# A change to a kernel

A Trainium2 kernel in Tile. Each change is traced through the code before it is run; then its result is given, and at the end why.

## The inputs

From the reference program:

~~~python
D_MODEL = 1024
BATCH = 1
SEQ = 256
DEPTH = 2
MEM_LEN = 256
DA_HEADS = 8
DA_HEAD_DIM = 64
DA_V_DIM = 2 * DA_HEAD_DIM
DA_WIDTH = DA_HEADS * DA_V_DIM
QK_WIDTH = DA_HEADS * 2 * DA_HEAD_DIM
LAMBDA_INIT_SCALE = 0.1
CONV_WIDTH = 512
CONV_K = 3
MEM_HEADS = 4
MEM_HEAD_DIM = 128
MEM_WIDTH = MEM_HEADS * MEM_HEAD_DIM
N_BRANCH = 3
ROPE_THETA = 10000.0
Q_BLOCK = 128
N_EXPERTS = 16
N_GROUPS = 4
EXPERTS_PER_GROUP = N_EXPERTS // N_GROUPS
TOP_K = 2
D_FF_EXPERT = 512
EXPERT_BLOCK = 128
LN_EPS = 1e-5
RMS_EPS = 1e-5
DEEPNORM_ALPHA = (2 * DEPTH) ** 0.25
DEEPNORM_BETA = (8 * DEPTH) ** -0.25
IN_SIZES = (QK_WIDTH, QK_WIDTH, DA_WIDTH, CONV_WIDTH, CONV_WIDTH, CONV_WIDTH, MEM_WIDTH, N_BRANCH * D_MODEL)
IN_COLS = sum(IN_SIZES)
IN_SPLITS = tuple(sum(IN_SIZES[:i + 1]) for i in range(len(IN_SIZES) - 1))
kernel_name = 'hybrid_diffattn_shortconv_memxattn_grouped_moe'
~~~

The reference program's inputs, by name, type and shape:

~~~text
x: float32 [1, 256, 1024]
mem: float32 [1, 256, 1024]
positions: int32 [1, 256]
w_in: float32 [2, 1024, 8192]
lambda_q1: float32 [2, 64]
lambda_k1: float32 [2, 64]
lambda_q2: float32 [2, 64]
lambda_k2: float32 [2, 64]
diff_subln_g: float32 [2, 128]
conv_w: float32 [2, 3, 512]
w_mem_kv: float32 [2, 1024, 1024]
w_br_attn: float32 [2, 1024, 1024]
w_br_conv: float32 [2, 512, 1024]
w_br_mem: float32 [2, 512, 1024]
w_out: float32 [2, 1024, 1024]
ln1_g: float32 [2, 1024]
ln1_b: float32 [2, 1024]
ln2_g: float32 [2, 1024]
ln2_b: float32 [2, 1024]
w_router: float32 [1024, 16]
router_bias: float32 [16]
w_exp_gate: float32 [2, 16, 1024, 512]
w_exp_up: float32 [2, 16, 1024, 512]
w_exp_down: float32 [2, 16, 512, 1024]
~~~

## The kernel

This version passes the check below.

~~~python
import math
from contextlib import ExitStack
import numpy as np
import concourse.bass as bass
import concourse.tile as tile
from concourse import mybir
from concourse.bass import ds
from concourse._compat import with_exitstack
F32 = mybir.dt.float32
F32R = mybir.dt.float32r
BF = mybir.dt.bfloat16
I32 = mybir.dt.int32
AF = mybir.ActivationFunctionType
OP = mybir.AluOpType
AX = mybir.AxisListType
PE = mybir.EngineType.PE
D = 1024
S = 256
DEPTH = 2
H = 8
KD = D // 128
E = 16
EG = 4
CAP = 64
FF = 512
ALPHA = (2 * DEPTH) ** 0.25
EPS = 1e-5
NEG = -1.0e30
TWO_PI = 2.0 * math.pi
C1 = 6.28125
C2 = float(np.float32(math.floor((TWO_PI - C1) * 2 ** 20) / 2 ** 20))
C3 = float(np.float32(TWO_PI - C1 - C2))
MAGIC = 12582912.0
RAW_BUFS = 9
HL_BUFS = 3
S_BUFS = 20
L_BUFS = 7
@with_exitstack
def trunk(ctx: ExitStack, tc: tile.TileContext, x, mem, positions, w_in, lq1, lk1, lq2, lk2, subln, conv_w,
          w_kv, w_ba, w_bc, w_bm, w_out, ln1_g, ln1_b, ln2_g, ln2_b, w_router, r_bias, w_eg, w_eu, w_ed,
          cst, out):
    nc = tc.nc
    const = ctx.enter_context(tc.tile_pool(name="const", bufs=1))
    sb = ctx.enter_context(tc.tile_pool(name="sb", bufs=1))
    ps = ctx.enter_context(tc.tile_pool(name="ps", bufs=1, space=bass.MemoryType.PSUM))
    ctx.enter_context(tc.manual_schedule(engines={PE}))
    def bank(shape, tag="g", dtype=F32):
        return ps.tile(shape, dtype, name="ps_" + tag, tag=tag, bufs=4)
    def big(shape, dtype, name):
        return sb.tile(shape, dtype, name=name, tag="L", bufs=L_BUFS)
    def small(shape, dtype, name):
        return sb.tile(shape, dtype, name=name, tag="S", bufs=S_BUFS)
    def row_bcast(src, n):
        return bass.AP(tensor=src.tensor, offset=src.offset, ap=[[0, 128], [1, n]])
    def ws(w, c0):
        return [((slice(0, 8),), w[:, c0:c0 + 256].rearrange("(k p) n -> p k n", p=128))], (8, 256)
    def mv(w, r0, c0):
        return [((slice(0, 4),), w[r0:r0 + 512, c0:c0 + 512].rearrange("(k p) n -> p k n", p=128))], (4, 512)
    def rows(w, r0):
        return [((slice(0, 2),), w[r0:r0 + 256, :].rearrange("(k p) n -> p k n", p=128))], (2, 1024)
    plan = []
    def plan_mem(l):
        plan.extend([ws(w_kv[l], 0), ws(w_kv[l], 256), mv(w_kv[l], 0, 512), mv(w_kv[l], 512, 512)])
    for l in range(DEPTH):
        wi = w_in[l]
        plan_mem(l)
        for p in range(4):
            plan += [ws(wi, p * 256), ws(wi, 1024 + p * 256)]
            if p % 2 == 0:
                c = 2048 + (p // 2) * 512
                plan += [mv(wi, 0, c), mv(wi, 512, c)]
        plan += [ws(wi, 4608), ws(wi, 4864)]
        for j in range(2):
            plan += [ws(wi, 4096 + j * 256), ws(wi, 3584 + j * 256), ws(wi, 3072 + j * 256)]
        for j in range(4):
            c = j * 256
            plan += [ws(wi, 5120 + i * 1024 + c) for i in range(3)]
            if 0 < j < 3:
                plan.append(rows(w_out[l], c - 256))
            plan.append(ws(w_ba[l], c))
            plan.append(([((slice(0, 4),), w_bc[l][:, c:c + 256].rearrange("(k p) n -> p k n", p=128)),
                          ((slice(4, 8),), w_bm[l][:, c:c + 256].rearrange("(k p) n -> p k n", p=128))],
                         (8, 256)))
        plan += [rows(w_out[l], 512), rows(w_out[l], 768)]
        plan += [mv(w_eg[l][0], 0, 0), mv(w_eg[l][0], 512, 0)]
        for e in range(E):
            plan += [mv(w_eu[l][e], 0, 0), mv(w_eu[l][e], 512, 0)]
            if e + 1 < E:
                plan += [mv(w_eg[l][e + 1], 0, 0), mv(w_eg[l][e + 1], 512, 0)]
            plan += [mv(w_ed[l][e], 0, 0), mv(w_ed[l][e], 0, 512)]
    raws = {}
    state = {"fetched": 0, "taken": 0}
    def fetch():
        i = state["fetched"]
        if i >= len(plan):
            return
        state["fetched"] = i + 1
        parts, (a, b) = plan[i]
        t = sb.tile([128, a, b], F32, name="raw", tag="raw", bufs=RAW_BUFS)
        for (sl,), src in parts:
            nc.sync.dma_start(t[:, sl, :], src)
        raws[i] = t
    def take(plain=False):
        i = state["taken"]
        state["taken"] = i + 1
        raw = raws.pop(i)
        a, b = plan[i][1]
        res = []
        for h in range(2):
            if (a, b) == (8, 256):
                src, shape = raw[:, :, h * 128:(h + 1) * 128], [128, 8, 128]
            else:
                src, shape = raw[:, h * (a // 2):(h + 1) * (a // 2), :], [128, a // 2, b]
                if plain and h:
                    res.append(src)
                    continue
            hi = sb.tile(shape, F32R, name="hi", tag="hi", bufs=HL_BUFS)
            lo = sb.tile(shape, F32R, name="lo", tag="lo", bufs=HL_BUFS)
            nc.scalar.activation(hi, src, AF.Copy)
            nc.vector.tensor_tensor(lo, src, hi.bitcast(F32), op=OP.subtract)
            res.append((hi, lo))
        fetch()
        return res
    def split(hi, lo, src, scale=None):
        if scale is None:
            nc.scalar.activation(hi, src, AF.Copy)
            nc.vector.tensor_tensor(lo, src, hi.bitcast(F32), op=OP.subtract)
        else:
            nc.scalar.activation(hi, src, AF.Copy, scale=scale)
            nc.vector.scalar_tensor_tensor(lo, src, scale, hi.bitcast(F32), op0=OP.mult, op1=OP.subtract)
    mm = nc.tensor.matmul
    def ws_block(dst, w, act, k0=0, n=8):
        (wh, wl), (ah, al) = w, act
        for k in range(n):
            mm(dst, wh[:, k0 + k, :], ah[:, k, :], start=(k == 0), stop=False)
            mm(dst, wh[:, k0 + k, :], al[:, k, :], start=False, stop=False)
        for k in range(n):
            mm(dst, wl[:, k0 + k, :], ah[:, k, :], start=False, stop=(k == n - 1))
    jp = const.tile([128, 128], I32, name="jp")
    nc.gpsimd.iota(jp, pattern=[[1, 128]], base=0, channel_multiplier=-1)
    mts = {}
    def load_mem(l, eng):
        mt = big([128, 2, D], F32, "mt")
        for t in range(2):
            eng.dma_start(mt[:, t, :], mem[0, t * 128:(t + 1) * 128, :])
        mts[l] = mt
    load_mem(0, nc.sync)
    fetch()
    fetch()
    xt = big([128, 2, D], F32, "xt")
    for t in range(2):
        nc.sync.dma_start(xt[:, t, :], x[0, t * 128:(t + 1) * 128, :])
    while state["fetched"] < RAW_BUFS:
        fetch()
    posi = small([128, S], I32, "posi")
    nc.scalar.dma_start(posi, row_bcast(positions[0], S))
    cc = const.tile([128, 2], F32, name="cc")
    nc.scalar.dma_start(cc, cst)
    lamv = []
    for i, a in enumerate((lq1, lk1, lq2, lk2)):
        t = small([128, DEPTH, 64], F32, f"lam{i}")
        nc.gpsimd.dma_start(t.rearrange("p a b -> p (a b)"), row_bcast(a, DEPTH * 64))
        lamv.append(t)
    subg = const.tile([128, DEPTH], F32, name="subg")
    nc.gpsimd.dma_start(subg, subln.rearrange("l p -> p l"))
    cw = const.tile([128, DEPTH, 3, 4], F32, name="cw")
    for l in range(DEPTH):
        for i in range(3):
            nc.gpsimd.dma_start(cw[:, l, i, :], conv_w[l][i].rearrange("(b p) -> p b", p=128))
    wr_raw = small([128, KD, E], F32, "wr_raw")
    nc.gpsimd.dma_start(wr_raw, w_router.rearrange("(k p) e -> p k e", p=128))
    rb = const.tile([128, E], F32, name="rb")
    nc.gpsimd.dma_start(rb, row_bcast(r_bias, E))
    gcol = const.tile([128, 2, DEPTH, KD], F32, name="gcol")
    for l in range(DEPTH):
        nc.gpsimd.dma_start(gcol[:, 0, l, :], ln1_g[l].rearrange("(k p) -> p k", p=128))
        nc.gpsimd.dma_start(gcol[:, 1, l, :], ln1_b[l].rearrange("(k p) -> p k", p=128))
    i64 = const.tile([128, CAP], F32, name="i64")
    nc.gpsimd.iota(i64, pattern=[[1, CAP]], base=1, channel_multiplier=0, allow_small_or_imprecise_dtypes=True)
    dec16 = const.tile([128, E], F32, name="dec16")
    nc.gpsimd.iota(dec16, pattern=[[-1, E]], base=E, channel_multiplier=0, allow_small_or_imprecise_dtypes=True)
    ident = const.tile([128, 128], F32, name="ident")
    nc.vector.tensor_scalar(ident, jp, 0.0, None, op0=OP.is_equal)
    identb = const.tile([128, 128], BF, name="identb")
    nc.vector.tensor_copy(identb, ident)
    before = const.tile([128, 128], BF, name="before")
    nc.vector.tensor_scalar(before, jp, 0.0, None, op0=OP.is_gt)
    cmask = const.tile([128, 128], F32, name="cmask")
    nc.vector.tensor_scalar(cmask, jp, 0.0, NEG, op0=OP.is_gt, op1=OP.mult)
    onesb = const.tile([128, 128], BF, name="onesb")
    nc.vector.memset(onesb, 1.0)
    mhalf = const.tile([128, 4], F32, name="mhalf")
    nc.gpsimd.memset(mhalf, -0.5)
    cmask2 = cmask[:, None, :].to_broadcast([128, 2, 128])
    def transposed(src):
        th, tl = big([128, KD, S], F32R, "th"), big([128, KD, S], F32R, "tl")
        for k in range(0, KD, 2):
            b = bank([128, 2, S])
            for a in range(2):
                for t in range(2):
                    nc.tensor.transpose(b[:, a, t * 128:(t + 1) * 128],
                                        src[:, t, (k + a) * 128:(k + a + 1) * 128], ident)
            split(th[:, k:k + 2, :], tl[:, k:k + 2, :], b)
        return th, tl
    def gain_shift(g, b):
        gb = big([128, 2, D], F32, "gb")
        nc.gpsimd.dma_start(gb[:, 0, :], row_bcast(g, D))
        nc.gpsimd.dma_start(gb[:, 1, :], row_bcast(b, D))
        return gb
    def rsqrt(v):
        nc.gpsimd.tensor_scalar(v, v, EPS, None, op0=OP.add)
        nc.gpsimd.tensor_tensor(v, v, mhalf[:, 0:1], op=OP.pow)
    def transposed_plain(src):
        th = big([128, KD, S], F32, "rT")
        for k in range(0, KD, 2):
            b = bank([128, 2, S])
            for a in range(2):
                for t in range(2):
                    nc.tensor.transpose(b[:, a, t * 128:(t + 1) * 128],
                                        src[:, t, (k + a) * 128:(k + a + 1) * 128], ident)
            nc.scalar.activation(th[:, k:k + 2, :], b, AF.Copy)
        return th
    def residual(xt, accs):
        sm = sb.tile([128, 2, 2], F32, name="rsum", bufs=2)
        nm = sb.tile([128, 2], F32, name="nmean", bufs=2)
        rstd = sb.tile([128, 2], F32, name="rstd", bufs=2)
        for t in range(2):
            for c in range(2):
                v = xt[:, t, c * 512:(c + 1) * 512]
                nc.vector.scalar_tensor_tensor(v, v, ALPHA, accs[t][c], op0=OP.mult, op1=OP.add,
                                               accum_out=sm[:, t, c:c + 1])
            nc.vector.tensor_scalar(nm[:, t:t + 1], sm[:, t, 0:1], sm[:, t, 1:2], -1.0 / D,
                                    op0=OP.add, op1=OP.mult)
            for c in range(2):
                v = xt[:, t, c * 512:(c + 1) * 512]
                nc.scalar.activation(v, v, AF.Identity, bias=nm[:, t:t + 1])
        for t in range(2):
            sq = small([128, D], BF, "sqx")
            nc.scalar.activation(sq, xt[:, t, :], AF.Square, scale=1.0 / 32, accum_out=rstd[:, t:t + 1])
            rsqrt(rstd[:, t:t + 1])
        return rstd
    def normalise(dst, src, rstd, gb, t):
        nc.vector.scalar_tensor_tensor(dst[:, t, :], src[:, t, :], rstd[:, t:t + 1], gb[:, 0, :],
                                       op0=OP.mult, op1=OP.mult)
        nc.vector.tensor_add(dst[:, t, :], dst[:, t, :], gb[:, 1, :])
    def layer_norm(xt, accs, gb):
        st = sb.tile([128, 2, 2, 6], F32, name="st")
        mvt = sb.tile([128, 2, 2], F32, name="mvt")
        for t in range(2):
            for c in range(2):
                v = xt[:, t, c * 512:(c + 1) * 512]
                nc.vector.scalar_tensor_tensor(v, v, ALPHA, accs[t][c], op0=OP.mult, op1=OP.add)
                nc.vector.bn_stats(st[:, t, c, :], v)
            nc.vector.bn_aggr(mvt[:, t, :], st[:, t])
            rsqrt(mvt[:, t, 1:2])
        for t in range(2):
            v = xt[:, t, :]
            nc.vector.scalar_tensor_tensor(v, v, mvt[:, t, 0:1], gb[:, 0, :], op0=OP.subtract, op1=OP.mult)
            nc.vector.scalar_tensor_tensor(v, v, mvt[:, t, 1:2], gb[:, 1, :], op0=OP.mult, op1=OP.add)
    kv = {}
    def mem_units(l):
        act = mT.pop(l)
        km = [small([128, 2, S], F32, "km") for _ in range(2)]
        vm = [small([128, 512], F32, "vm") for _ in range(2)]
        kv[l] = km, vm
        for j in range(2):
            b = bank([128, 2, S])
            w = take()
            for i in range(2):
                ws_block(b[:, i, :], w[i], act)
                yield 2600
            nc.scalar.activation(km[j], b, AF.Copy)
        yield from mv_units(act, vm)
    def mv_units(act, dsts):
        ah, al = act
        b = [bank([128, 512]) for _ in range(2)]
        for i in range(2):
            w = take()
            for h in range(2):
                wh, wl = w[h]
                for a, ww in ((ah, wh), (al, wh), (ah, wl)):
                    for kk in range(2):
                        k = 4 * i + 2 * h + kk
                        for t in range(2):
                            mm(b[t], a[:, k, t * 128:(t + 1) * 128], ww[:, kk, :],
                               start=(k == 0 and a is ah and ww is wh),
                               stop=(k == KD - 1 and ww is wl))
                yield 2600
        for t in range(2):
            nc.scalar.activation(dsts[t], b[t], AF.Copy)
    mT = {0: transposed(mts.pop(0))}
    for _ in mem_units(0):
        pass
    xT = transposed(xt)
    posf = small([128, S], F32, "posf")
    nc.vector.tensor_copy(posf, posi)
    ang = small([128, S], F32, "ang")
    nc.vector.tensor_scalar(ang, posf, cc[:, 0:1], None, op0=OP.mult)
    rope = {}
    for name, quarter in (("sin", 0.0), ("cos", 0.25)):
        n = small([128, S], F32, "n")
        nc.vector.tensor_scalar(n, ang, 1.0 / TWO_PI, quarter, op0=OP.mult, op1=OP.add)
        nc.vector.tensor_scalar(n, n, MAGIC, None, op0=OP.add)
        nc.vector.tensor_scalar(n, n, MAGIC, None, op0=OP.subtract)
        r = small([128, S], F32, "r")
        nc.vector.scalar_tensor_tensor(r, n, -C1, ang, op0=OP.mult, op1=OP.add)
        nc.vector.scalar_tensor_tensor(r, n, -C2, r, op0=OP.mult, op1=OP.add)
        nc.vector.scalar_tensor_tensor(r, n, -C3, r, op0=OP.mult, op1=OP.add)
        if quarter:
            nc.vector.tensor_scalar(r, r, math.pi / 2, None, op0=OP.add)
        nc.vector.tensor_scalar(n, r, math.pi, -TWO_PI, op0=OP.is_gt, op1=OP.mult)
        nc.vector.tensor_add(r, r, n)
        nc.vector.tensor_scalar(n, r, -math.pi, TWO_PI, op0=OP.is_lt, op1=OP.mult)
        nc.vector.tensor_add(r, r, n)
        nc.vector.tensor_scalar(r, r, 3.1415925, -3.1415925, op0=OP.min, op1=OP.max)
        tab = const.tile([128, S], F32, name=name)
        if quarter:
            nc.scalar.activation(tab, r, AF.Sin)
        else:
            nc.scalar.activation(tab, r, AF.Sin, scale=cc[:, 1:2])
        rope[name] = tab
    cosb = rope["cos"][:, None, :].to_broadcast([128, 2, S])
    sinb = rope["sin"][:, None, :].to_broadcast([128, 2, S])
    lsum = const.tile([128, 2, DEPTH], F32, name="lsum")
    for i in range(2):
        pr = small([128, DEPTH, 64], F32, "pr")
        nc.vector.tensor_mul(pr, lamv[2 * i], lamv[2 * i + 1])
        nc.vector.tensor_reduce(lsum[:, i, :], pr, axis=AX.X, op=OP.add)
    lexp = const.tile([128, 2, DEPTH], F32, name="lexp")
    nc.scalar.activation(lexp, lsum, AF.Exp)
    nlam = const.tile([128, DEPTH], F32, name="nlam")
    nc.vector.tensor_sub(nlam, lexp[:, 1, :], lexp[:, 0, :])
    subs = const.tile([128, DEPTH], F32, name="subs")
    for l in range(DEPTH):
        lam_init = 0.8 - 0.6 * math.exp(-0.3 * l)
        nc.vector.tensor_scalar(nlam[:, l:l + 1], nlam[:, l:l + 1], -lam_init, None, op0=OP.add)
        nc.vector.tensor_scalar(subs[:, l:l + 1], subg[:, l:l + 1], 1.0 - lam_init, None, op0=OP.mult)
    wr, bw = [], []
    def router_consts():
        ones = small([128, 128], F32, "ones")
        nc.gpsimd.memset(ones, 1.0)
        for l in range(DEPTH):
            w, wb = const.tile([128, KD, 32], F32, name=f"wr{l}"), small([128, KD, E], F32, "wb")
            nc.gpsimd.memset(w, 0.0)
            nc.vector.tensor_mul(w[:, :, 0:E], wr_raw, gcol[:, 0, l, :, None].to_broadcast([128, KD, E]))
            nc.vector.tensor_mul(wb, wr_raw, gcol[:, 1, l, :, None].to_broadcast([128, KD, E]))
            wr.append(w)
            b = bank([128, E])
            for k in range(KD):
                mm(b, ones, wb[:, k, :], start=(k == 0), stop=(k == KD - 1))
            t = const.tile([128, E], F32, name=f"bw{l}")
            nc.vector.tensor_add(t, b, rb)
            bw.append(t)
    def proj(l, xT, qk, vt, br, late2):
        def one():
            b = bank([128, 2, S])
            w = take()
            for i in range(2):
                ws_block(b[:, i, :], w[i], xT)
                yield 2600
            return b
        for p in range(4):
            for nm in ("q", "k"):
                b = yield from one()
                sw = small([128, 2, S], F32, "sw")
                for o in (0, 64):
                    nc.scalar.activation(sw[o:o + 32], b[o + 32:o + 64], AF.Copy)
                    nc.scalar.activation(sw[o + 32:o + 64], b[o:o + 32], AF.Copy)
                r = small([128, 2, S], F32, nm)
                nc.vector.tensor_mul(r, b, cosb)
                nc.vector.tensor_mul(sw, sw, sinb)
                nc.vector.tensor_add(r, r, sw)
                qk[p, nm] = r
            if p % 2 == 0:
                c = (p // 2) * 512
                yield from mv_units(xT, [vt[:, t, c:c + 512] for t in range(2)])
        qm = [small([128, 2, S], F32, "qm") for _ in range(2)]
        for j in range(2):
            b = yield from one()
            nc.scalar.activation(qm[j], b, AF.Copy)
        br["qm"] = qm
        for j in range(2):
            b = yield from one()
            cu = small([128, 2, S], F32, "cu")
            nc.scalar.activation(cu, b, AF.Copy)
            b = yield from one()
            z = small([128, 2, S], F32, "z")
            nc.vector.tensor_mul(z, b, cu)
            y = small([128, 2, S], F32, "y")
            for i in range(2):
                c = [cw[:, l, tap, 2 * j + i:2 * j + i + 1] for tap in range(3)]
                nc.vector.tensor_scalar(y[:, i, :], z[:, i, :], c[2], None, op0=OP.mult)
                for sh, w in ((1, c[1]), (2, c[0])):
                    nc.vector.scalar_tensor_tensor(y[:, i, sh:], z[:, i, :S - sh], w, y[:, i, sh:],
                                                   op0=OP.mult, op1=OP.add)
            b = yield from one()
            nc.vector.tensor_mul(y, b, y)
            late2()
            ych, ycl = br["c"]
            split(ych[:, 2 * j:2 * j + 2, :], ycl[:, 2 * j:2 * j + 2, :], y)
    def softmax_parts(b, width, scale, n=2):
        st = sb.tile([128, 3, 2], F32, name="smm", bufs=4)
        nc.vector.tensor_reduce(st[:, 0, :n], b, axis=AX.X, op=OP.max)
        nc.vector.tensor_scalar(st[:, 0, :n], st[:, 0, :n], -scale, None, op0=OP.mult)
        p = small([128, n, width], F32, "p")
        for c in range(n):
            nc.scalar.activation(p[:, c, :], b[:, c, :], AF.Exp, scale=scale, bias=st[:, 0, c:c + 1],
                                 accum_out=st[:, 1, c:c + 1])
        nc.vector.reciprocal(st[:, 2, :n], st[:, 1, :n])
        return p, st[:, 2, :]
    def attention(l, p, qk, vt, yT, fill):
        q, k = qk.pop((p, "q")), qk.pop((p, "k"))
        probs = {}
        segs = ((0, 128), (128, 384))
        for h in range(2):
            st = sb.tile([128, 3, 2, 2], F32, name="sm", bufs=4)
            bs = [bank([128, 384], "acc") for _ in range(2)]
            for qb in range(2):
                for c in range(2):
                    r = slice(64 * c, 64 * c + 64)
                    mm(bs[c][:, segs[qb][0]:segs[qb][1]], q[r, h, qb * 128:(qb + 1) * 128],
                       k[r, h, 0:128 * (qb + 1)], start=True, stop=True)
            pr = []
            for c in range(2):
                d = bs[c].rearrange("p (a b) -> p a b", b=128)[:, 0:3:2, :]
                nc.vector.tensor_add(d, d, cmask2)
                for qb in range(2):
                    nc.vector.tensor_reduce(st[:, 0, c, qb:qb + 1], bs[c][:, segs[qb][0]:segs[qb][1]],
                                            axis=AX.X, op=OP.max)
            nc.vector.tensor_scalar(st[:, 0], st[:, 0], -0.125, None, op0=OP.mult)
            for c in range(2):
                e = small([128, 384], F32, "p")
                for qb in range(2):
                    sl = slice(*segs[qb])
                    nc.scalar.activation(e[:, sl], bs[c][:, sl], AF.Exp, scale=0.125,
                                         bias=st[:, 0, c, qb:qb + 1], accum_out=st[:, 1, c, qb:qb + 1])
                pr.append(e)
            nc.vector.reciprocal(st[:, 2], st[:, 1])
            nc.vector.tensor_scalar(st[:, 2, 1], st[:, 2, 1], nlam[:, l:l + 1], None, op0=OP.mult)
            for qb in range(2):
                sl = slice(*segs[qb])
                nc.vector.tensor_scalar(pr[1][:, sl], pr[1][:, sl], st[:, 2, 1, qb:qb + 1], None, op0=OP.mult)
                nc.vector.scalar_tensor_tensor(pr[0][:, sl], pr[0][:, sl], st[:, 2, 0, qb:qb + 1], pr[1][:, sl],
                                               op0=OP.mult, op1=OP.add)
            probs[h] = pr[0]
        fill(6000)
        aT = []
        for h in range(2):
            b = bank([128, 3, 128], "acc")
            for i in range(3):
                nc.tensor.transpose(b[:, i, :], probs[h][:, i * 128:(i + 1) * 128], ident)
            a = small([128, 3, 128], F32, "aT")
            nc.scalar.activation(a, b, AF.Copy)
            aT.append(a)
        fill(2600)
        o = bank([128, 2, 2, 128], "acc")
        for h in range(2):
            c = (2 * p + h) * 128
            a = aT[h]
            mm(o[:, h, 0, :], a[:, 0, :], vt[:, 0, c:c + 128], start=True, stop=True)
            mm(o[:, h, 1, :], a[:, 1, :], vt[:, 0, c:c + 128], start=True, stop=False)
            mm(o[:, h, 1, :], a[:, 2, :], vt[:, 1, c:c + 128], start=False, stop=True)
        sq = small([128, 128], F32, "sq")
        ss = sb.tile([128, 2, 2], F32, name="ss", bufs=2)
        for h in range(2):
            for qb in range(2):
                nc.scalar.activation(sq, o[:, h, qb, :], AF.Square, scale=128.0 ** -0.5,
                                     accum_out=ss[:, h, qb:qb + 1])
        ss4 = ss.rearrange("p a b -> p (a b)")
        nc.gpsimd.tensor_scalar(ss4, ss4, EPS, None, op0=OP.add)
        nc.gpsimd.tensor_tensor(ss4, ss4, mhalf, op=OP.pow)
        on = small([128, 2, 2, 128], F32, "on")
        nc.vector.tensor_mul(on, o, ss[:, :, :, None].to_broadcast([128, 2, 2, 128]))
        fill(2600)
        b = bank([128, 2, S], "acc")
        for h in range(2):
            for qb in range(2):
                nc.tensor.transpose(b[:, h, qb * 128:(qb + 1) * 128], on[:, h, qb, :], ident)
        split(yT[0][:, 2 * p:2 * p + 2, :], yT[1][:, 2 * p:2 * p + 2, :], b, subs[:, l:l + 1])
    def mem_attention(l, br, fill, late2):
        km, vm = kv.pop(l)
        qm = br["qm"]
        for h0 in (0, 2):
            probs = []
            for h in (h0, h0 + 1):
                b = bank([128, 2, S], "acc")
                for qb in range(2):
                    mm(b[:, qb, :], qm[h // 2][:, h % 2, qb * 128:(qb + 1) * 128], km[h // 2][:, h % 2, :], start=True, stop=True)
                pr, rc = softmax_parts(b, S, 128.0 ** -0.5)
                for qb in range(2):
                    nc.vector.tensor_scalar(pr[:, qb, :], pr[:, qb, :], rc[:, qb:qb + 1], None, op0=OP.mult)
                probs.append(pr)
            fill(5200)
            pT = []
            for i in range(2):
                b = bank([128, 2, S], "acc")
                for qb in range(2):
                    for m in range(2):
                        nc.tensor.transpose(b[:, m, qb * 128:(qb + 1) * 128],
                                            probs[i][:, qb, m * 128:(m + 1) * 128], ident)
                a = small([128, 2, S], F32, "pT")
                nc.scalar.activation(a, b, AF.Copy)
                pT.append(a)
            fill(2600)
            b = bank([128, 2, S], "acc")
            for i in range(2):
                h = h0 + i
                for m in range(2):
                    mm(b[:, i, :], vm[m][:, h * 128:(h + 1) * 128], pT[i][:, m, :], start=(m == 0), stop=(m == 1))
            late2()
            ymh, yml = br["m"]
            split(ymh[:, h0:h0 + 2, :], yml[:, h0:h0 + 2, :], b)
    def mixers(l, xT):
        qk, br = {}, {}
        vt = big([128, 2, D], F32, "vt")
        yT = []
        def late():
            yT.extend([big([128, KD, S], F32R, "yh"), big([128, KD, S], F32R, "yl")])
        def late2():
            if "c" in br:
                return
            ch, cl = big([128, KD, S], F32R, "ch"), big([128, KD, S], F32R, "cl")
            br["c"] = ch[:, 0:4, :], cl[:, 0:4, :]
            br["m"] = ch[:, 4:8, :], cl[:, 4:8, :]
        gen = proj(l, xT, qk, vt, br, late2)
        def fill(ns):
            while ns > 0:
                try:
                    ns -= next(gen)
                except StopIteration:
                    return
        for p in range(4):
            while (p, "k") not in qk or (p % 2 == 0 and p // 2 not in br):
                try:
                    next(gen)
                except StopIteration:
                    break
                if p % 2 == 0 and state["taken"] >= state["v_end"][l][p // 2]:
                    br[p // 2] = True
            if p == 0:
                late()
            if p == 1 and l == 0:
                router_consts()
            attention(l, p, qk, vt, yT, fill)
        while "qm" not in br:
            next(gen)
        mem_attention(l, br, fill, late2)
        for _ in gen:
            pass
        acc = None
        def out_proj(j, m):
            nonlocal acc
            if acc is None:
                acc = [[bank([128, 512], "acc") for _ in range(2)] for _ in range(2)]
            w = take()
            def one(i, a, ww, t):
                for c in range(2):
                    mm(acc[t][c], a[:, i, t * 128:(t + 1) * 128], ww[:, 0, c * 512:(c + 1) * 512],
                       start=(j == 0 and i == 0 and a is m[0] and ww is w[i][0]),
                       stop=(j == 3 and i == 1 and ww is w[i][1]))
            steps = [(i, a, ww) for i in range(2) for a, ww in ((m[0], w[i][0]), (m[1], w[i][0]), (m[0], w[i][1]))]
            if j < 3:
                for st in steps:
                    for t in range(2):
                        one(*st, t)
            else:
                for t in range(2):
                    for st in steps:
                        one(*st, t)
        ms = []
        for j in range(4):
            tg = []
            for i in range(3):
                b = bank([128, 2, S])
                w = take()
                for h in range(2):
                    ws_block(b[:, h, :], w[h], xT)
                t = small([128, 2, S], F32, "tg")
                nc.scalar.activation(t, b, AF.Tanh, scale=0.5)
                tg.append(t)
            if 0 < j < 3:
                out_proj(j - 1, ms[j - 1])
            prods = [bank([128, 2, S])]
            w = take()
            for h in range(2):
                ws_block(prods[0][:, h, :], w[h], yT)
            w = take()
            for i, k0 in ((0, 0), (1, 4)):
                b = bank([128, 2, S])
                for h in range(2):
                    ws_block(b[:, h, :], w[h], br["c" if i == 0 else "m"], k0, 4)
                prods.append(b)
            for i in range(3):
                nc.vector.scalar_tensor_tensor(tg[i], tg[i], 1.0, prods[i], op0=OP.add, op1=OP.mult)
                if i:
                    nc.vector.tensor_add(tg[0], tg[0], tg[i])
            mh = small([128, 2, S], F32R, "mh")
            ml = small([128, 2, S], F32R, "ml")
            split(mh, ml, tg[0], 0.5)
            ms.append((mh, ml))
        out_proj(2, ms[2])
        out_proj(3, ms[3])
        return acc
    state["v_end"] = {}
    base = 0
    for l in range(DEPTH):
        state["v_end"][l] = [base + 8, base + 14]
        base += 4 + 8 + 4 + 2 + 6 + 24 + 6 * E
    def route(l, rT, rstd):
        def rt(shape, name, dtype=F32):
            return sb.tile(shape, dtype, name=name)
        b = bank([32, S])
        for k in range(KD):
            mm(b, wr[l][:, k, :], rT[:, k, :], start=(k == 0), stop=(k == KD - 1))
        lt = small([32, S], F32, "lt")
        nc.scalar.activation(lt, b, AF.Copy)
        b2 = bank([128, 2, 32])
        for t in range(2):
            nc.tensor.transpose(b2[:, t, :], lt[:, t * 128:(t + 1) * 128], ident[0:32, 0:32])
        sh = [128, 2, E]
        v = nc.vector
        lg, l2, key, asb, gw = rt(sh, "lg"), rt(sh, "l2"), rt(sh, "key"), rt(sh, "asb", BF), rt(sh, "gw")
        og = rt([128, 2, 4], "og")
        mx = rt([128, 6, 2], "mx")
        col = lambda i, t: mx[:, i, t:t + 1]
        T = range(2)
        for t in T:
            v.scalar_tensor_tensor(lg[:, t], b2[:, t, 0:E], rstd[:, t:t + 1], bw[l], op0=OP.mult, op1=OP.add)
        oh = [rt(sh, f"oh{i}") for i in range(2)]
        def first_of_max(src, i, dst):
            v.tensor_reduce(mx[:, i, :], src, axis=AX.X, op=OP.max)
            for t in T:
                v.scalar_tensor_tensor(key[:, t], src[:, t], col(i, t), dec16, op0=OP.is_equal, op1=OP.mult)
            v.tensor_reduce(mx[:, 2 + i, :], key, axis=AX.X, op=OP.max)
            for t in T:
                v.tensor_scalar(dst[:, t], key[:, t], col(2 + i, t), None, op0=OP.is_equal)
        first_of_max(lg, 0, oh[0])
        v.tensor_reduce(og.rearrange("p t g -> p (t g)"), oh[0].rearrange("p t (g e) -> p (t g) e", g=4),
                        axis=AX.X, op=OP.max)
        v.scalar_tensor_tensor(l2, oh[0], NEG, lg, op0=OP.mult, op1=OP.add)
        v.tensor_scalar(og, og, 1.0, -NEG, op0=OP.subtract, op1=OP.mult)
        v.tensor_tensor(l2.rearrange("p t (g e) -> p (t g) e", g=4), l2.rearrange("p t (g e) -> p (t g) e", g=4),
                        og.rearrange("p t g -> p (t g)")[:, :, None].to_broadcast([128, 8, 4]), op=OP.add)
        first_of_max(l2, 1, oh[1])
        v.tensor_add(asb, oh[0], oh[1])
        b = bank([128, 3, E])
        mm(b[:, 0, :], before, asb[:, 0, :], start=True, stop=True)
        mm(b[:, 1, :], onesb, asb[:, 0, :], start=True, stop=False)
        mm(b[:, 1, :], before, asb[:, 1, :], start=False, stop=True)
        mm(b[:, 2, :], onesb, asb[:, 0, :], start=True, stop=False)
        mm(b[:, 2, :], onesb, asb[:, 1, :], start=False, stop=True)
        slot = rt(sh, "slot")
        v.scalar_tensor_tensor(slot, b[:, 0:2, :], 1.0, asb, op0=OP.add, op1=OP.mult)
        cnti = rt([128, 1], "cnti", I32)
        v.tensor_reduce(cnti, b[:, 2, :], axis=AX.X, op=OP.max)
        w2, w1 = mx[:, 4, :], mx[:, 5, :]
        v.tensor_sub(w2, mx[:, 1, :], mx[:, 0, :])
        nc.scalar.activation(w2, w2, AF.Exp)
        v.tensor_scalar(w1, w2, 1.0, None, op0=OP.add)
        v.reciprocal(w1, w1)
        v.tensor_mul(w2, w2, w1)
        for t in T:
            v.tensor_scalar(gw[:, t], oh[0][:, t], col(5, t), None, op0=OP.mult)
            v.scalar_tensor_tensor(gw[:, t], oh[1][:, t], col(4, t), gw[:, t], op0=OP.mult, op1=OP.add)
        gx = rt(sh, "gx")
        v.scalar_tensor_tensor(gx, slot, CAP + 0.5, gw, op0=OP.is_ge, op1=OP.mult)
        v.tensor_scalar(gx, gx, 1.0 / ALPHA, None, op0=OP.mult)
        gp = rt([128, 2, E, 3], "gp", BF)
        rem = rt(sh, "rem")
        v.tensor_copy(gp[:, :, :, 0], gw)
        v.tensor_sub(rem, gw, gp[:, :, :, 0])
        v.tensor_copy(gp[:, :, :, 1], rem)
        v.tensor_sub(rem, rem, gp[:, :, :, 1])
        v.tensor_copy(gp[:, :, :, 2], rem)
        return slot, gx, gp, cnti
    def overflow(l, xt, gx):
        xf = big([128, KD, S], F32, "xf")
        for k in range(0, KD, 2):
            b = bank([128, 2, S])
            for a in range(2):
                for t in range(2):
                    nc.tensor.transpose(b[:, a, t * 128:(t + 1) * 128],
                                        xt[:, t, (k + a) * 128:(k + a + 1) * 128], ident)
            nc.vector.tensor_copy(xf[:, k:k + 2, :], b)
        with tc.For_i(0, E, 1) as e:
            pr = []
            for w in (w_eg[l], w_eu[l]):
                b = [bank([128, FF]) for _ in range(2)]
                for k in range(KD):
                    wt = small([128, FF], F32, "wt")
                    nc.sync.dma_start(wt, w[ds(e, 1), k * 128:(k + 1) * 128, :].rearrange("o p n -> p (o n)"))
                    for t in range(2):
                        mm(b[t], xf[:, k, t * 128:(t + 1) * 128], wt, start=(k == 0), stop=(k == KD - 1))
                pr.append(b)
            hT = big([128, 4, S], F32, "hTx")
            for t in range(2):
                hx = small([128, FF], F32, "hx")
                nc.scalar.activation(hx, pr[0][t], AF.Silu)
                nc.vector.tensor_mul(hx, pr[1][t], hx)
                b = bank([128, 4, 128], "acc")
                for f in range(4):
                    nc.tensor.transpose(b[:, f, :], hx[:, f * 128:(f + 1) * 128], ident)
                nc.vector.tensor_copy(hT[:, :, t * 128:(t + 1) * 128], b)
            for c in range(2):
                b = [bank([128, 512], "acc") for _ in range(2)]
                for f in range(4):
                    wt = small([128, 512], F32, "wt")
                    nc.sync.dma_start(wt, w_ed[l][ds(e, 1), f * 128:(f + 1) * 128, c * 512:(c + 1) * 512]
                                      .rearrange("o p n -> p (o n)"))
                    for t in range(2):
                        mm(b[t], hT[:, f, t * 128:(t + 1) * 128], wt, start=(f == 0), stop=(f == 3))
                for t in range(2):
                    v = xt[:, t, c * 512:(c + 1) * 512]
                    nc.vector.scalar_tensor_tensor(v, b[t], gx[:, t, ds(e, 1)], v, op0=OP.mult, op1=OP.add)
    def moe(l, xt, rT, rstd, gb):
        slot, gx, gp, cnti = route(l, rT, rstd)
        src, xt = xt, big([128, 2, D], F32, "xt")
        xh, xl = big([128, 2, D], F32R, "xh"), big([128, 2, D], F32R, "xl")
        for t in range(2):
            normalise(xt, src, rstd, gb, t)
            split(xh[:, t, :], xl[:, t, :], xt[:, t, :])
        most = nc.values_load(cnti[0:1, 0:1], min_val=0, max_val=S)
        with tc.If(most > CAP):
            overflow(l, xt, gx)
        PF, PD, XG, CT, GS = {}, {}, {}, {}, {}
        def places(g):
            pf = small([128, 2, EG, CAP], F32R, "pf")
            nc.vector.tensor_tensor(pf, i64[:, None, None, :].to_broadcast([128, 2, EG, CAP]),
                                    slot[:, :, g * EG:(g + 1) * EG, None].to_broadcast([128, 2, EG, CAP]),
                                    op=OP.is_equal)
            PF[g] = pf
        def gather(g):
            h = [big([128, 4, EG, 2 * CAP], F32R, f"xg{i}") for i in range(2)]
            h.append(small([128, 2, EG, CAP], F32, "xgf"))
            XG[g] = h
            pf = PF[g]
            for k in range(KD):
                yield
                b = bank([128, 2, EG, CAP])
                for i, xs in enumerate((xh, xl)):
                    full = k >= KD - 2
                    for t in range(2):
                        mm(b[:, 0 if full else i], xs[:, t, k * 128:(k + 1) * 128], pf[:, t],
                           start=(t == 0 and not (full and i)), stop=(t == 1 and not (full and not i)))
                if full:
                    src, dst = b[:, 0], h[2][:, k - KD + 2]
                else:
                    src, dst = b, h[k // 4][:, k % 4].rearrange("p e (h s) -> p h e s", h=2)
                if g == 0 and k % 2:
                    nc.vector.tensor_copy(dst, src)
                else:
                    nc.scalar.activation(dst, src, AF.Copy)
        def scatter_maps(g):
            pd = small([128, 2 * EG, 2, CAP], BF, "pd")
            nc.scalar.activation(pd, PF[g].bitcast(F32).rearrange("p t e s -> p (t e) s")[:, :, None, :]
                                 .to_broadcast([128, 2 * EG, 2, CAP]), AF.Copy)
            yield
            b = bank([128, EG, 4])
            for e in range(EG):
                for t in range(2):
                    mm(b[:, e, 0:3], pd[:, t * EG + e], gp[:, t, g * EG + e, :], start=(t == 0), stop=(t == 1))
            gs = sb.tile([128, EG], F32, name="gs", bufs=2)
            nc.vector.tensor_reduce(gs, b[:, :, 0:3], axis=AX.X, op=OP.add)
            GS[g] = gs
            CT[g] = [small([128, 2, S], F32R, "ct") for _ in range(2)]
            for e in range(0, EG, 2):
                yield
                b = bank([128, 2, S])
                for i in range(2):
                    for t in range(2):
                        mm(b[:, i, t * 128:(t + 1) * 128], pd[:, t * EG + e + i], identb, start=True, stop=True)
                nc.scalar.activation(CT[g][e // 2], b, AF.Copy)
        def group(g):
            places(g)
            yield from gather(g)
            yield from scatter_maps(g)
            yield
        prep = group(0)
        for _ in range(KD + 1):
            next(prep)
        acc = [[bank([128, 512], "acc") for _ in range(2)] for _ in range(2)]
        def up(e, mid=None):
            b = bank([128, FF])
            xg = XG[e // EG]
            w0 = take()
            w1 = take(plain=True)
            for n, w in enumerate((w0[0], w0[1], w1[0])):
                if n == 2:
                    for kk in range(2):
                        mm(b[0:CAP], xg[2][:, kk, e % EG, :], w1[1][:, kk, :], start=False, stop=False)
                    if mid is not None:
                        mid()
                for ww in w:
                    for kk in range(2):
                        mm(b, xg[n // 2][:, 2 * (n % 2) + kk, e % EG, :], ww[:, kk, :],
                           start=(n == 0 and kk == 0 and ww is w[0]), stop=(n == 2 and kk == 1 and ww is w[1]))
            r = small([CAP, FF], F32, "up")
            nc.scalar.activation(r, b[CAP:128], AF.Copy)
            nc.vector.tensor_tensor(r, b[0:CAP], r, op=OP.add)
            return r
        def hidden(gate, upv):
            b = bank([128, 4, CAP])
            for f in range(4):
                nc.tensor.transpose(b[:, f, :], gate[:, f * 128:(f + 1) * 128], ident[0:CAP, 0:CAP])
            h = small([128, 4, 2 * CAP], F32R, "hT")
            split(h[:, :, 0:CAP], h[:, :, CAP:], b)
            return h
        def down(e, h):
            ys = []
            for c in range(2):
                b = bank([128, 512])
                w = take()
                for i in range(2):
                    for ww in w[i]:
                        for kk in range(2):
                            f = 2 * i + kk
                            mm(b, h[:, f, :], ww[:, kk, :], start=(f == 0 and ww is w[i][0]),
                               stop=(f == 3 and ww is w[i][1]))
                yh, yl = small([128, 512], F32R, "yh"), small([128, 512], F32R, "yl")
                split(yh, yl, b, GS[e // EG][:, e % EG:e % EG + 1])
                ys.append((yh, yl))
            return ys
        def combine(e, ys):
            ct = CT[e // EG][e % EG // 2]
            for t in range(2):
                for c in range(2):
                    for i in range(2):
                        mm(acc[t][c], ct[:, e % 2, t * 128:(t + 1) * 128], ys[c][i],
                           start=(e == 0 and i == 0), stop=(e == E - 1 and i == 1))
        g_cur = up(0)
        for _ in prep:
            pass
        nc.scalar.activation(g_cur, g_cur, AF.Silu)
        pend = None
        for e in range(E):
            u = up(e)
            nc.vector.tensor_mul(g_cur, g_cur, u)
            hid, h = g_cur, []
            if e % EG == 0 and e // EG + 1 < E // EG:
                prep = group(e // EG + 1)
            if e % EG < 3:
                for _ in range(4):
                    next(prep, None)
            if e == E - 4 and l + 1 < DEPTH:
                load_mem(l + 1, nc.gpsimd)
            if e == E - 2 and l + 1 < DEPTH:
                mT[l + 1] = transposed(mts.pop(l + 1))
            if e + 1 < E:
                g_cur = up(e + 1, lambda: h.append(hidden(hid, None)))
                nc.scalar.activation(g_cur, g_cur, AF.Silu)
            else:
                h.append(hidden(hid, None))
            if pend is not None:
                combine(*pend)
            pend = e, down(e, h[0])
        combine(*pend)
        return xt, acc
    for l in range(DEPTH):
        acc = mixers(l, xT)
        gb = gain_shift(ln1_g[l], ln1_b[l])
        rstd = residual(xt, acc)
        rT = transposed_plain(xt)
        xt, acc = moe(l, xt, rT, rstd, gb)
        layer_norm(xt, acc, gain_shift(ln2_g[l], ln2_b[l]))
        if l + 1 < DEPTH:
            units = mem_units(l + 1)
            ns = 0
            while ns < 10000:
                ns += next(units)
            xT = transposed(xt)
            for _ in units:
                pass
        else:
            for t in range(2):
                nc.sync.dma_start(out[0, t * 128:(t + 1) * 128, :], xt[:, t, :])
_INS = ['x', 'mem', 'positions', 'w_in', 'lambda_q1', 'lambda_k1', 'lambda_q2', 'lambda_k2', 'diff_subln_g',
        'conv_w', 'w_mem_kv', 'w_br_attn', 'w_br_conv', 'w_br_mem', 'w_out', 'ln1_g', 'ln1_b', 'ln2_g', 'ln2_b',
        'w_router', 'router_bias', 'w_exp_gate', 'w_exp_up', 'w_exp_down']
def _consts():
    inv = (10000.0 ** (-np.arange(0, 64, 2, dtype=np.float64) / 64)).astype(np.float32)
    sign = np.where((np.arange(128) // 32) % 2 == 0, -1.0, 1.0).astype(np.float32)
    return np.stack([np.tile(inv, 4), sign], axis=1)
def kernel(**inputs):
    import concourse.bacc as bacc
    from concourse.bass_utils import run_bass_kernel_spmd
    nc = bacc.Bacc("TRN2", target_bir_lowering=False, num_devices=1)
    arrays, args = {}, []
    for name in _INS:
        a = np.ascontiguousarray(inputs[name])
        arrays["in_" + name] = a
        args.append(nc.dram_tensor("in_" + name, a.shape, mybir.dt.from_np(a.dtype), kind="ExternalInput").ap())
    arrays["consts"] = _consts()
    args.append(nc.dram_tensor("consts", arrays["consts"].shape, F32, kind="ExternalInput").ap())
    args.append(nc.dram_tensor("out_0", (1, S, D), F32, kind="ExternalOutput").ap())
    with tile.TileContext(nc) as tc:
        trunk(tc, *args)
    r = run_bass_kernel_spmd(nc, [arrays], core_ids=[0])
    return r.results[0]["out_0"]
~~~

## The check

Each version is built for the chip and then run in the instruction-level simulator with its race detector on. The run must end, and the outputs must be finite and agree with the reference within bounds. A version can fail by a data race, a semaphore race, a deadlock, NaN or inf, wrong values, a read of memory that it has not written, or a refusal by the build. The simulator fills memory that was never written with NaN and refuses most reads of bytes that still belong to an earlier tile. Tile gives a tile its slot at its first write; tiles of one tag take their slots in the order in which the code first writes them, while other ready work may be reordered; a deadlock over slots is found when the kernel is built.

## Change 1, to the kernel above

~~~diff
--- before.py
+++ after.py
@@ -31,10 +31,10 @@
 C2 = float(np.float32(math.floor((TWO_PI - C1) * 2 ** 20) / 2 ** 20))
 C3 = float(np.float32(TWO_PI - C1 - C2))
 MAGIC = 12582912.0
-RAW_BUFS = 9
+RAW_BUFS = 10
 HL_BUFS = 3
-S_BUFS = 20
-L_BUFS = 7
+S_BUFS = 17
+L_BUFS = 6
 @with_exitstack
 def trunk(ctx: ExitStack, tc: tile.TileContext, x, mem, positions, w_in, lq1, lk1, lq2, lk2, subln, conv_w,
           w_kv, w_ba, w_bc, w_bm, w_out, ln1_g, ln1_b, ln2_g, ln2_b, w_router, r_bias, w_eg, w_eu, w_ed,
~~~

### Trace

1. The diff is one hunk of three constants. `RAW_BUFS` goes 9 to 10: tag `raw`, the weight prefetch ring and the loop `while state["fetched"] < RAW_BUFS`. `S_BUFS` goes 20 to 17: tag `S`, all `small` tiles. `L_BUFS` goes 7 to 6: tag `L`, all `big` tiles. No shape, PSUM bank or semaphore line changes.

2. Space. A `raw` tile is [128, 8, 256], [128, 4, 512] or [128, 2, 1024] F32, each 8192 bytes per partition. The largest `L` tiles, such as [128, 2, 1024] or [128, 8, 256], also take 8192 bytes. The largest `S` tiles, such as [128, 2, 256] F32 or `sqx` [128, 1024] BF, take 2048 bytes. The change is +8192 − 8192 − 3·2048 = −6144 bytes. The footprint shrinks, so there is no refusal for space.

3. The ring. At start, `fetch()` twice plus the loop issue 10 loads into 10 slots. Each `take()` pops one index and then calls `fetch()`, which writes the slot whose readers were the `activation` and `tensor_tensor` of that take. With `plain=True` the second half is read directly by matmuls in `up`, so that slot frees later. Those matmuls need no newer raw tile. The ring closes.

4. Tag `L` at startup. `mt` is written first, then `xt`, then `th`, `tl` of `transposed(mts.pop(0))`: 4 slots. `mt` is last read by those transposes. `mem_units(0)` reads the memory `th`, `tl`. `xT = transposed(xt)` then takes 2 more, reaching 6 even if nothing has been released. Startup fits.

5. Tag `L` in `mixers(0, xT)`. After the memory pair is released, `xt`, `th`, `tl` occupy 3 slots. `vt` is first written by `mv_units` at p = 0: 4. `late()` gives `yh`, `yl`, first written by the closing `split(yT[0]..., yT[1]...)` of attention p = 0: 6. All six slots are now taken.

6. Then `late2()` makes `ch`, `cl`, written by `split(ych[...], ycl[...], y)` or by the split in `mem_attention`. Question: which of the six can be released first? `vt` is last read by `mm(o[:, h, 1, :], a[:, 2, :], vt[:, 1, c:c + 128], ...)` at p = 3. That releases one slot, so `ch` can be written by the scalar `activation`. `cl` needs another.

7. Candidates for the second slot, one at a time. `xt` is read and written by `residual(xt, acc)`, which consumes `acc` from the end of `mixers`. `th`, `tl` of `xT` are read by `ws_block(b[:, h, :], w[h], xT)` for every j = 0..3 of the gate loop. `yh`, `yl` are read by `ws_block(prods[0][:, h, :], w[h], yT)` for every j up to 3. `ch` is read in the same loop with `br["c"]` and `br["m"]`.

8. Can those last readers run before `cl` is written? At j = 0, `ws_block(b[:, h, :], w[h], br["c" if i == 0 else "m"], k0, 4)` issues `mm(dst, wh[...], al[:, k, :], ...)`, where `al` is a slice of `cl`. `ctx.enter_context(tc.manual_schedule(engines={PE}))` keeps the PE in the written order, so the matmuls of j = 1..3, which read `xT` and `yT`, stand behind that one. It waits for `cl`; `cl` waits for a slot; every slot is held by a tile whose last reader stands behind it. In numbers, `xt`, `th`, `tl`, `yh`, `yl`, `ch`, `cl` are 7 tiles needed at once with 6 slots. The old value of 7 is exactly this count once `vt` has gone.

9. Could the order differ and escape it? If `cl` takes the slot of `vt` first, `ch` lacks one and the same j = 0 matmul needs it. The scalar and vector engines may be reordered, but none of these seven lifetimes depends on that. Nothing in `mixers` rewrites `xt` under a new tile. The cycle holds on every schedule.

10. Remaining place, `S` at 17. Around attention p = 0, the holders are `km` ×2, `vm` ×2, `wr_raw`, `q`, `k`, a few `sw`/`r`, two `p` per head and `aT`: about a dozen. In the gate loop, `tg` ×3 with two `mh`/`ml` pairs is less. No shortage is established in these phases. The MoE phase is denser, with `pf`, `xgf`, `pd`, `ct` and `up`, but comes later than step 8.

11. Forecast. The ring and the space total close. The `L` shortage in the first layer's mixers is certain and precedes any MoE question. A wait cycle over slots is found while the kernel is built, before any value can be computed, so a deadlock is expected rather than a space refusal.

Verdict before the run: it deadlocks (chance of passing: 2 in 100).

### Result

The version deadlocked.

~~~text
DeadlockException: Deadlock detected!
Tile cl_1855 (needed by I-1857, InstTensorTensor from kernel.py::127) is waiting for a slot of tag 'L' of pool 'sb' (bufs=6); all of that tag's slots are held by ch_1854, th_366, tl_367, xt_75, yh_642, yl_643.
Tile hi_2438 (needed by I-2440, InstActivation from kernel.py::119) is waiting for a slot of tag 'hi' (without tag= or offset=, a tile's tag is its name) of pool 'sb' (bufs=3); all of that tag's slots are held by hi_2364, hi_2368, hi_2434.
Tile raw_2442 (needed by I-2443, InstDMACopy from kernel.py::101) is waiting for a slot of tag 'raw' (without tag= or offset=, a tile's tag is its name) of pool 'sb' (bufs=10); all of that tag's slots are held by raw_1741, raw_1823, raw_1918, raw_2000, raw_2068, raw_2130, raw_2192, raw_2253, raw_2314, raw_2372.
If the tiles on a line above must be live at the same time, raise bufs= for their tag or give some of them another tag.
  line 895, in kernel: with tile.TileContext(nc) as tc:
~~~

## Trying a fix

Step 8 found this fault: `cl_1855` waits on tag `L`, `bufs=6`, held by `ch_1854`, `th_366`, `tl_367`, `xt_75`, `yh_642`, `yl_643`. `L_BUFS = 6` set it off. The `hi` and `raw` lines wait behind it. Seven coexisting tiles need a seventh slot.

~~~diff
--- before.py
+++ after.py
@@ -35,5 +35,5 @@
 HL_BUFS = 3
 S_BUFS = 17
-L_BUFS = 6
+L_BUFS = 7
 @with_exitstack
 def trunk(ctx: ExitStack, tc: tile.TileContext, x, mem, positions, w_in, lq1, lk1, lq2, lk2, subln, conv_w,
~~~

Seven `L` slots hold the seven tiles once `vt` is released, as in the passing kernel. The total is then 8192 − 3·2048 = 2048 bytes above that kernel; counting all tags gives about 208384 of about 212,800 bytes. The hidden risk is `S` at 17: the densest point found, e = 2 in `moe`, holds about 14 tiles including `pend`, two `xgf` and four `ct`. Both margins favour a pass. Chance of passing: 88 in 100.

The patched version passed the check.

The pass confirms that seven `L` slots end the wait, and that 10 `raw` and 17 `S` slots build and run with them; no chip ran it. The patch cures the fault. It gives up the lower `L` count, so the kernel takes 2048 bytes more per partition than the first one, where change 1 saved 6144. The forecast's 208384 and "about 14 tiles" remain hand counts. No other place needs mending.

## Why change 1 failed

The rule comes from the code and the message: tiles of one tag that must be live together may not outnumber its slots. Before the change `L_BUFS = 7` gave the set of step 8 exactly its seven slots, once `vt` had gone.

Behind the j = 0 matmul stand also the `out_proj` matmuls, whose `acc` `residual(xt, acc)` consumes, so `xt` cannot go first either.

On a chip. The build stops while the instructions are being ordered, so no program exists and nothing reaches a chip.

The trace in hindsight. Steps 7 and 8 decided it.

Step 9 has one false clause. It says that if `cl` came first, "the same j = 0 matmul needs it", meaning `ch`. The matmul named in step 8 reads `al`, a slice of `cl`; `ch` is read by the `ah` matmul just before it. Nor can `cl` come first, since `split` writes `hi` and its `tensor_tensor` reads it. The conclusion stands.

Step 10's "about a dozen" is an estimate. It left the MoE phase uncounted; the patched version shows that 17 `S` slots are enough there too.

To carry over. When a change lowers the slot count of a shared tag, list the tiles that must be live together at the densest point, and check whether each holder's last use must come after the waiting tile's first write, through the data or through an engine kept in written order.
